# A change to a kernel

A Trainium2 kernel in Tile. Each change is traced through the code before it is run; then its result is given, and at the end why.

## The inputs

From the reference program:

~~~python
D_MODEL = 1024
BATCH = 1
SEQ = 1024
DEPTH = 2
GRID_W = 64
CTX_LEN = 256
N_MIXERS = 2
HEAD_DIM = 64
NORM_EPS = 1e-6
ATTN_SCALE = HEAD_DIM ** -0.5
A_HEADS = 16
A_KV_HEADS = 4
A_GROUP = A_HEADS // A_KV_HEADS
A_WIDTH = A_HEADS * HEAD_DIM
A_KV_WIDTH = A_KV_HEADS * HEAD_DIM
A_IN = 2 * A_WIDTH + 2 * A_KV_WIDTH
ROPE_THETA = 10000.0
ROPE_AXIS_DIM = HEAD_DIM // 2
ROPE_HALF = ROPE_AXIS_DIM // 2
Q_BLOCK = 128
B_HEADS = 16
B_WIDTH = B_HEADS * HEAD_DIM
B_IN = 4 * B_WIDTH
WIN_R = 8
WIN_C = 16
N_A_LAYERS = (DEPTH + N_MIXERS - 1) // N_MIXERS
N_B_LAYERS = DEPTH // N_MIXERS
kernel_name = "hybrid_gqa_natten_prefix_dit"
_drawn_inputs = setup_inputs
def setup_inputs(seed: int = 0) -> dict:
    key = jax.random.key(seed)
    ks = jax.random.split(key, 20)
    f32 = jnp.float32
    d = D_MODEL
    nrm = lambda k, shp, s: (jax.random.normal(k, shp, f32) * s)
    return {
        "x": nrm(ks[0], (BATCH, SEQ, d), 1.0),
        "c": nrm(ks[1], (BATCH, d), 1.0),
        "ctx": nrm(ks[2], (BATCH, CTX_LEN, d), 1.0),
        "c_ctx": nrm(ks[3], (d,), 1.0),
        "norm_g": 1.0 + nrm(ks[4], (DEPTH, d), 0.02),
        "w_mod": nrm(ks[5], (DEPTH, d, 3 * d), 0.5 * d ** -0.5),
        "b_mod": nrm(ks[6], (DEPTH, 3 * d), 0.01),
        "a_w_in": nrm(ks[7], (N_A_LAYERS, d, A_IN), d ** -0.5),
        "a_q_norm_g": 1.0 + nrm(ks[8], (N_A_LAYERS, HEAD_DIM), 0.02),
        "a_k_norm_g": 1.0 + nrm(ks[9], (N_A_LAYERS, HEAD_DIM), 0.02),
        "a_w_out": nrm(ks[10], (N_A_LAYERS, A_WIDTH, d), A_WIDTH ** -0.5),
        "b_w_in": nrm(ks[11], (N_B_LAYERS, d, B_IN), d ** -0.5),
        "b_rpb": nrm(ks[12], (N_B_LAYERS, B_HEADS, 2 * WIN_R - 1, 2 * WIN_C - 1), 0.02),
        "b_w_out": nrm(ks[13], (N_B_LAYERS, B_WIDTH, d), B_WIDTH ** -0.5),
        "final_norm_g": 1.0 + nrm(ks[14], (d,), 0.02),
    }
def setup_inputs(seed=0):
    import zlib
    import numpy as np
    out = dict(_drawn_inputs(seed))
    spreads = {}
    factors = {'ctx': 3.171,
     'norm_g': 8.0,
     'b_mod': 8.0,
     'a_q_norm_g': 8.0,
     'a_k_norm_g': 8.0,
     'b_rpb': 59.029,
     'final_norm_g': 8.337}
    for name, (base, spread) in spreads.items():
        noise = np.random.default_rng([zlib.crc32(name.encode()), seed]).standard_normal(out[name].shape)
        drawn = base * np.exp(spread * noise) if base else spread * noise
        out[name] = __import__('jax').numpy.asarray(drawn.astype(out[name].dtype))
    for name, factor in factors.items():
        out[name] = (out[name] * factor).astype(out[name].dtype)
    return out
~~~

## The kernel

This version passes the check below. Parts that the changes do not touch are left out, as marked.

~~~python
from contextlib import ExitStack
import numpy as np
import concourse.bass as bass
import concourse.tile as tile
from concourse import mybir
from concourse.masks import make_identity
from concourse._compat import with_exitstack
F32 = mybir.dt.float32
F16 = mybir.dt.float16
BF16 = mybir.dt.bfloat16
AF = mybir.ActivationFunctionType
ALU = mybir.AluOpType
AX = mybir.AxisListType
PSUM = bass.MemoryType.PSUM
DRAM = bass.MemoryType.DRAM
P = 128
D = 1024
KT = D // P
NX = 8
NC = 2
NT = NX + NC
TOK = NT * P
HD = 64
NH = 16
NKV = 4
EPS = 1e-6
WS = 32.0
CSH = 3.0
NEG = -1.0e30
GW, GR = 64, 16
def timeline(items):
    live = [[g, float(a), (float(b) - a) / tot, 0.0] for g, a, b, tot in items]
    while live:
        it = min(live, key=lambda e: e[1] + e[2] * e[3])
        try:
            c = next(it[0])
            it[3] += c
            yield c
        except StopIteration:
            live.remove(it)
def once(f):
    f()
    yield 1.0
def run_all(g):
    for _ in g:
        pass
@with_exitstack
def trunk_kernel(ctx, tc, x, cx, cc, norm_g, b_cols, sel_c, w_mod, b_mod, a_w_in, a_qg, a_kg, a_w_out,
                 b_w_in, rpb, rpbf, b_w_out, fin_g, cos_t, sin_t, mask_q, mask_k, out):
    nc = tc.nc
    V, S, G, T, DM = nc.vector, nc.scalar, nc.gpsimd, nc.tensor, nc.sync
    main = ctx.enter_context(tc.tile_pool(name="main", bufs=1))
    com = ctx.enter_context(tc.tile_pool(name="com", bufs=2))
    dram = ctx.enter_context(tc.tile_pool(name="dram", bufs=1, space=DRAM))
    psum = ctx.enter_context(tc.tile_pool(name="psum", bufs=2, space=PSUM))
    def ps_pj(name, dt=F32, shape=(P, 512)):
        return psum.tile(list(shape), dt, name=name, tag="pj", bufs=2)
    def ps_mx(name, dt=F32, shape=(P, 512)):
        return psum.tile(list(shape), dt, name=name, tag="mx", bufs=2)
    def ps_st(name):
        return psum.tile([P, 512], F32, name=name, tag="st", bufs=2)
    def ps_pv(name):
        return psum.tile([P, 2, 129], F32, name=name, tag="pv", bufs=2)
    start_order = ExitStack()
    start_order.enter_context(tc.manual_schedule(engines={mybir.EngineType.SP}))
    idf = main.tile([P, P], F32, name="idf")
    make_identity(nc, idf)
    id16 = main.tile([P, P], F16, name="id16")
    V.tensor_copy(id16, idf)
    mhalf = main.tile([P, 8], F32, name="mhalf")
    V.memset(mhalf, -0.5)
    cct = main.tile([P, 2 * KT], F32, name="cct")
    DM.dma_start(cct, cc)
    cth = main.tile([P, 2 * KT], F32, name="cth")
    S.activation(cth, cct, AF.Tanh, scale=0.5)
    s2 = main.tile([P, KT, 32], F32, name="s2")
    G.memset(s2, 0.0)
    V.scalar_tensor_tensor(s2[:, :, 0:2], cth.rearrange("p (a b) -> p a b", b=2), 1.0,
                           cct.rearrange("p (a b) -> p a b", b=2), op0=ALU.add, op1=ALU.mult)
    sel = main.tile([P, 2], F32, name="sel")
    DM.dma_start(sel, sel_c)
    ng = main.tile([P, 2, KT], F32, name="ng")
    DM.dma_start(ng, norm_g)
    bsc = main.tile([P, 2, 2, KT], F32, name="bsc")
    DM.dma_start(bsc, b_cols)
    gb = main.tile([P, 2, KT], F32, name="gb")
    V.scalar_tensor_tensor(gb.rearrange("p a b -> p (a b)"), bsc[:, 1].rearrange("p a b -> p (a b)"), 1.0,
                           ng.rearrange("p a b -> p (a b)"), op0=ALU.add, op1=ALU.mult)
    hg = main.tile([P, 2, KT], F32, name="hg")
    V.tensor_scalar_mul(hg, ng, 0.5)
    acol = [main.tile([P, KT, 2], F32, name=f"acol{l}") for l in range(2)]
    scol = [main.tile([P, KT, 2], F32, name=f"scol{l}") for l in range(2)]
    gate_d = dram.tile([2, 2, D], F32, name="gate_d")
    def mod_cols(l, kt, pool=None):
        if pool is not None:
            tiles = []
            for j in range(2):
                wm = pool.tile([P, 4, 2, P], F32, name=f"wm{l}{kt}{j}", tag="wm", bufs=7)
# ... lines 99 to 102 left out
        else:
            tiles = []
            for j in range(KT // 2):
                st = com.tile([P, 2, 2, P], F32, name=f"wm{l}{kt}{j}", tag="stage", bufs=4)
# ... lines 107 to 113 left out
        row = ap.tile([P, 2, P], F32, name=f"mrow{l}{kt}", tag="mrow", bufs=1)
# ... lines 115 to 118 left out
        V.tensor_scalar(acol[l][:, kt, :], pc[:, 1, :], hg[:, l, kt:kt + 1], gb[:, l, kt:kt + 1], op0=ALU.mult,
                        op1=ALU.add)
        V.tensor_scalar(scol[l][:, kt, :], pc[:, 0, :], 0.5, bsc[:, 0, l, kt:kt + 1], op0=ALU.mult, op1=ALU.add)
    def mod_gates(l):
        ps = ps_mx(f"pmg{l}")
        for step in range(KT // 2):
            for j in range(4):
                kt, n = 2 * step + j // 2, j % 2
                st = com.tile([P, 512], F32, name=f"wg{l}{step}{j}", tag="stage", bufs=4)
                DM.dma_start(st, w_mod[l, kt * P:(kt + 1) * P, 2 * D + n * 512:2 * D + n * 512 + 512])
                T.matmul(ps[32 * j:32 * j + 2, :], s2[:, kt, 0:2], st, start=step == 0, stop=step == KT // 2 - 1)
            yield 910
        for j in range(2):
            row = ap.tile([2, 512], F32, name=f"row{l}{j}", tag="row", bufs=2)
            DM.dma_start(row, b_mod[l:l + 1, 2 * D + j * 512:2 * D + j * 512 + 512].broadcast_to([2, 512]))
            for i in range(2):
                V.scalar_tensor_tensor(row, ps[64 * i + 32 * j:64 * i + 32 * j + 2, :], 0.5, row, op0=ALU.mult,
                                       op1=ALU.add)
            V.tensor_scalar_mul(row, row, 1.0 / WS)
            DM.dma_start(gate_d[l, :, j * 512:j * 512 + 512], row)
        yield 100
    def rstd_from(pool, ss, n, mul, add, tag):
        ms = pool.tile([P, 8], F32, name="ms_" + tag, tag="ms" + tag, bufs=2)
        V.tensor_scalar(ms[:, 0:n], ss, mul, add, op0=ALU.mult, op1=ALU.add)
        rs = pool.tile([P, 8], F32, name="rs_" + tag, tag="rs" + tag, bufs=2)
        G.tensor_tensor(rs[:, 0:n], ms[:, 0:n], mhalf[:, 0:n], op=ALU.pow)
        return rs
    def ln_tile(pool, xt, l, s, hi, lo, c0, nm):
        jk = pool.tile([P, D], BF16, name="xj" + nm, tag="xj", bufs=1)
        ss = pool.tile([P, 1], F32, name="lss" + nm, tag="lss", bufs=2)
        S.activation(jk, xt, AF.Square, accum_out=ss)
        rs = rstd_from(pool, ss, 1, 1.0 / D, EPS, "ln")
        V.tensor_scalar_mul(xt, xt, rs[:, 0:1])
        for hf in range(2):
# ... lines 153 to 156 left out
            tf = pool.tile([P, 4, P], F32, name=f"tf{nm}{hf}", tag="tf", bufs=2)
# ... lines 158 to 165 left out
    def load_w(wt, src_ap, kt0, nk, width, nm):
        st = com.tile([P, 512], F32, name="ws" + nm, tag="stage", bufs=4)
        ins = src_ap(st)
        h = wt[:, 0, kt0:kt0 + nk, :].rearrange("p a b -> p (a b)")
        o = wt[:, 1, kt0:kt0 + nk, :].rearrange("p a b -> p (a b)")
        S.activation(h, st, AF.Copy, scale=WS)
        V.scalar_tensor_tensor(o, st, WS, h, op0=ALU.mult, op1=ALU.subtract)
        return ins
    def proj24(ps_out, lhs, rhs):
        n = 0
        for kt in range(KT):
            for a, b in ((0, 0), (0, 1), (1, 0)):
                T.matmul(ps_out, lhs(a, kt), rhs(b, kt), start=n == 0, stop=n == 3 * KT - 1)
                n += 1
    x_hi = main.tile([P, KT, NX * P], F16, name="x_hi", tag="X0")
    x_lo = main.tile([P, KT, NX * P], F16, name="x_lo", tag="X1")
    xstage = [main.tile([P, 4, D], F32, name=f"xstage{j}", tag=f"Y{j}") for j in range(2)]
    tc.swap_default_side()
    ypool = ExitStack()
    yp = ypool.enter_context(tc.tile_pool(name="yp", bufs=1))
    oc_hi = yp.tile([P, KT, NC * P], F16, name="oc_hi")
    oc_lo = yp.tile([P, KT, NC * P], F16, name="oc_lo")
    tc.swap_default_side()
    apool = ExitStack()
    ap = apool.enter_context(tc.tile_pool(name="apool", bufs=1))
    xc_hi = ap.tile([P, KT, NC * P], F16, name="xc_hi")
    xc_lo = ap.tile([P, KT, NC * P], F16, name="xc_lo")
    k1 = ap.tile([P, NKV, TOK], F16, name="k1")
    k2 = ap.tile([P, NKV, TOK], F16, name="k2")
    v1 = ap.tile([P, NT, NKV, 129], F16, name="v1")
    G.memset(k2[64:65], 1.0)
    G.memset(v1[:, :, :, 64:65], 2.0 * WS * WS)
    gcq = ap.tile([P, NX, HD], F32, name="gcq")
    gsq = ap.tile([P, NX, HD], F32, name="gsq")
    gcol = ap.tile([P, HD], F32, name="gq")
    gks = ap.tile([P, HD], F32, name="gk")
    def hA(part, kt, t):
        if t < NX:
            return (x_hi, x_lo)[part][:, kt, t * P:(t + 1) * P]
        return (xc_hi, xc_lo)[part][:, kt, (t - NX) * P:(t - NX + 1) * P]
    def norm_rope_split(pool, psv, nt, nh, t0, gc, gs, gplain, nm):
        n = nt * nh
        qn = pool.tile([P, 4, HD], F32, name="qn" + nm, tag="qb", bufs=2)
        S.copy(qn, psv)
        sq = pool.tile([P, 4, HD], F32, name="sq" + nm, tag="qa", bufs=2)
        G.tensor_tensor(sq, qn, qn, op=ALU.mult)
        ss = pool.tile([P, 4], F32, name="qss" + nm, tag="qss", bufs=2)
        V.tensor_reduce(ss, sq, axis=AX.X, op=ALU.add)
        rs = rstd_from(pool, ss, n, 1.0 / HD, EPS * WS * WS, "q")
        V.tensor_tensor(qn, qn, rs[:, 0:n].unsqueeze(2).broadcast_to([P, n, HD]), op=ALU.mult)
        t1 = pool.tile([P, 4, HD], F32, name="t1" + nm, tag="qa", bufs=2)
        q16 = pool.tile([P, 4, 2, HD], F16, name="q16" + nm, tag="q16", bufs=2)
        if t0 < NX:
            t2 = pool.tile([P, 4, HD], F32, name="t2" + nm, tag="qc", bufs=2)
# ... lines 220 to 234 left out
    lp = lpool.enter_context(tc.tile_pool(name="lpool", bufs=1))
    gck = lp.tile([P, NX, HD], F32, name="gck")
    gsk = lp.tile([P, NX, HD], F32, name="gsk")
    wkv = lp.tile([P, 2, KT, 512], F16, name="wkv")
    def a_src(kt0, nk, ncol):
        starts = ncol
        wd = 512 // (nk * len(starts))
        step = starts[1] - starts[0] if len(starts) > 1 else wd
        def f(st):
            for j in range(nk):
                a = a_w_in[(kt0 + j) * P:(kt0 + j + 1) * P, starts[0]:starts[0] + 1]
                src = bass.AP(a.tensor, a.offset, [[2560, P], [step, len(starts)], [1, wd]])
                ins = DM.dma_start(st[:, j * (512 // nk):(j + 1) * (512 // nk)].rearrange("p (r c) -> p r c", c=wd),
                                   src)
            return ins
        return f
    ct = lp.tile([P, NX, HD], F32, name="ct")
    sn = lp.tile([P, NX, HD], F32, name="sn")
    def load_tables():
        DM.dma_start(ct, cos_t)
        DM.dma_start(sn, sin_t)
        DM.dma_start(gcol, a_qg[0:1, :].broadcast_to([P, HD]))
        DM.dma_start(gks, a_kg[0:1, :].broadcast_to([P, HD]))
        V.tensor_scalar_mul(gcol, gcol, HD ** -0.5)
        for g, c_, s_ in ((gks, gck, gsk), (gcol, gcq, gsq)):
            gv = g.unsqueeze(1).broadcast_to([P, NX, HD])
            G.tensor_tensor(c_, ct, gv, op=ALU.mult)
            G.tensor_tensor(s_, sn, gv, op=ALU.mult)
    xts = {}
    def ln_pre(t):
        xt = xstage[t // 4][:, t % 4] if t < NX else lp.tile([P, D], F32, name=f"xt{t}", tag="xt", bufs=2)
        DM.dma_start(xt, x[t * P:(t + 1) * P, :] if t < NX else cx[(t - NX) * P:(t - NX + 1) * P, :])
        jk = lp.tile([P, D], BF16, name=f"xj{t}", tag="xj", bufs=1)
        ss = lp.tile([P, 1], F32, name=f"xss{t}", tag="lss", bufs=2)
        S.activation(jk, xt, AF.Square, accum_out=ss)
        rs = rstd_from(lp, ss, 1, 1.0 / D, EPS, "ln")
        V.tensor_scalar_mul(xt, xt, rs[:, 0:1])
        xts[t] = xt
    def h_kt(t0, n, kt):
        s, hi, lo, c0 = (0, x_hi, x_lo, t0 * P) if t0 < NX else (1, xc_hi, xc_lo, 0)
        ps = ps_pj(f"pl{t0}{kt}", shape=(P, n, P))
        for j in range(n):
            T.transpose(ps[:, j, :], xts[t0 + j][:, kt * P:(kt + 1) * P], idf)
        tf = lp.tile([P, 4, P], F32, name=f"tf{t0}{kt}", tag="tf", bufs=2)
        S.activation(tf[:, 0:n], ps, AF.Identity, scale=acol[0][:, kt, s:s + 1], bias=scol[0][:, kt, s:s + 1])
        c = slice(c0, c0 + n * P)
        tv = tf[:, 0:n].rearrange("p a b -> p (a b)")
        V.tensor_copy(hi[:, kt, c], tv)
        V.tensor_tensor(lo[:, kt, c], tv, hi[:, kt, c], op=ALU.subtract)
    def kv_mm(ps, t, kt):
        for n, (a, b) in enumerate(((0, 0), (0, 1), (1, 0))):
            T.matmul(ps, hA(a, kt, t), wkv[:, b, kt, :], start=kt == 0 and n == 0, stop=kt == KT - 1 and n == 2)
# ... lines 287 to 299 left out
    def ps_kv(t):
        tag = "st" if t % 4 < 2 else "pv"
        return psum.tile([P, 512], F32, name=f"pkv{t}", tag=tag, bufs=2)
# ... lines 303 to 306 left out
    for kt in range(KT):
# ... lines 308 to 320 left out
    for kt in range(KT):
# ... lines 322 to 326 left out
        for kt in range(KT):
# ... lines 328 to 333 left out
    o_hi = main.tile([P, KT, NX * P], F16, name="oa_hi", tag="Y0")
    o_lo = main.tile([P, KT, NX * P], F16, name="oa_lo", tag="Y1")
    apool2 = ExitStack()
    aq = apool2.enter_context(tc.tile_pool(name="aq", bufs=2))
    apool3 = ExitStack()
    aj = apool3.enter_context(tc.tile_pool(name="aj", bufs=2))
    NPAIR = NH // 2
# ... lines 341 to 344 left out
    def a_load(u):
        wa[u] = aj.tile([P, 2, KT, 256], F16, name=f"wa{u}", tag="wa", bufs=2)
        for j in range(KT // 2):
            ins = load_w(wa[u], a_src(2 * j, 2, [u * P, 1536 + u * P]), 2 * j, 2, 256, f"a{u}{j}")
            if u == 3:
                hold["dma"] = ins.ins
            yield 1.0
    def a_proj(u, at):
        q16s = {}
        def mm(b):
            wt = wa[u]
            pt_ = b // 2
            if b % 2 == 0:
                n = PTN[pt_]
                pairs[(u, pt_)] = tuple(
                    aq.tile([P, 2, n * P], F16, name=f"{w}{u}{pt_}", tag=f"{w}{pt_}", bufs=2) for w in ("q1", "q2")
                ) + (aq.tile([P, n, P], F32, name=f"sz{u}{pt_}", tag=f"sz{pt_}", bufs=2),
                     [aq.tile([P, 4, 3], F32, name=f"mxp{u}{pt_}{i}", tag=f"mxp{i}", bufs=3) for i in range(2)])
            sz = pairs[(u, pt_)][2]
            ps = ps_pj(f"pa{u}{b}", shape=(P, 2, 2, P))
            for i in range(2):
# ... lines 366 to 375 left out
            th = aj.tile([P, 2 * P], F32, name=f"th{u}{b}", tag="th", bufs=2)
            zf = ps[:, 1].rearrange("p t f -> p (t f)")
            S.activation(th, zf, AF.Tanh, scale=0.5 / WS)
            o = 2 * (b % 2)
            V.scalar_tensor_tensor(sz[:, o:o + 2].rearrange("p t f -> p (t f)"), th, 1.0, zf, op0=ALU.add,
                                   op1=ALU.mult)
        def post(b):
            q1, q2 = pairs[(u, b // 2)][0:2]
            pt = ps_mx(f"pqt{u}{b}", dt=F16, shape=(P, 4, P))
            for j in range(4):
                T.transpose(pt[:, j, :], q16s[b][:, j].rearrange("p a d -> p (a d)"), id16)
            c = slice((b % 2) * 256, (b % 2) * 256 + 256)
            S.copy(q1[:, :, c].rearrange("p h (t q) -> p h t q", q=P), pt.rearrange("p (t h) q -> p h t q", h=2))
            V.tensor_copy(q2[0:64, :, c], q1[0:64, :, c])
            yield 220
        def mgen(b):
            q1, _, _, mxs = pairs[(u, b // 2)]
            g = u // 2
            for i in range(2):
                if b < NX // 2:
                    for t in (2 * (b % 2), 2 * (b % 2) + 1):
                        for ch in range(2):
                            pm = ps_mx(f"pm{u}{b}{i}{t}{ch}")
                            T.matmul(pm, q1[0:64, i, t * P:(t + 1) * P], k1[0:64, g, ch * 512:(ch + 1) * 512],
                                     start=True, stop=True)
                            V.tensor_reduce(mxs[i][:, t, ch:ch + 1], pm, axis=AX.X, op=ALU.max)
                            yield 220
                pm = ps_mx(f"pmc{u}{b}{i}", shape=(P, 2, 256))
                t0 = 2 * (b % 2)
                for j in range(2):
                    T.matmul(pm[:, j, :], q1[0:64, i, (t0 + j) * P:(t0 + j + 1) * P], k1[0:64, g, NX * P:TOK],
                             start=True, stop=True)
                V.tensor_reduce(mxs[i][:, t0:t0 + 2, 2], pm, axis=AX.X, op=ALU.max)
                yield 220
        def rows(pt_):
            q2, mxs = pairs[(u, pt_)][1], pairs[(u, pt_)][3]
            n = PTN[pt_]
            for i in range(2):
                if pt_ < 2:
                    mx = aq.tile([P, 4], F32, name=f"mx{u}{pt_}{i}", tag="mxa", bufs=2)
# ... lines 416 to 418 left out
                nm16 = aq.tile([P, 4], F16, name=f"nm{u}{pt_}{i}", tag="nm", bufs=2)
                V.tensor_scalar(nm16[:, 0:n], mx[:, 0:n], -1.0, CSH, op0=ALU.mult, op1=ALU.add)
                put_rows(nm16, q2, i, n, f"{u}{pt_}{i}")
                yield 200
        items = []
        for b in range(NT // 2):
            v = at + 0.2 * b
            items.append((mm(b), v, v + 0.2, 5120))
            items.append((post(b), v + 0.29, v + 0.30, 220))
            m = 2200 if b < 4 else 440
            items.append((mgen(b), v + 0.31, v + 0.31 + 0.2 * m / 2200, m))
            if b in (1, 3, 4):
                v += 0.52 if b < 4 else 0.36
                items.append((rows(b // 2), v, v + 0.02, 400))
        return items
    def put_rows(nm16, q2, i, ntile, nm):
        for c0 in range(0, ntile, 4):
            n = min(4, ntile - c0)
            pr = ps_mx(f"pr{nm}{c0}")
            for j in range(n):
                T.matmul(pr[64:65, j * P:(j + 1) * P], nm16[:, c0 + j:c0 + j + 1], id16, start=True, stop=True)
            S.copy(q2[64:65, i, c0 * P:(c0 + n) * P], pr[64:65, 0:n * P])
    def o_evict(pool, pv, og, ot, sz, t0, i, nm):
        oc = pool.tile([P, 2, HD], F32, name="oc" + nm, tag="oc", bufs=2)
        S.copy(oc, pv[:, :, 65:129])
        rs = pool.tile([P, 2], F32, name="ors" + nm, tag="ors", bufs=2)
        V.reciprocal(rs, pv[:, :, 64])
        V.tensor_tensor(oc, pv[:, :, 0:HD], oc, op=ALU.add)
        for t in range(2):
            V.scalar_tensor_tensor(og[:, ot + t, i * HD:(i + 1) * HD], oc[:, t], rs[:, t:t + 1],
                                   sz[:, t0 + t, i * HD:(i + 1) * HD], op0=ALU.mult, op1=ALU.mult)
    nsplit = [0]
    def p_split(hi, lo, p32, every=7):
        nsplit[0] += 1
        eng = V if nsplit[0] % every == 0 else G
        eng.tensor_tensor(lo, p32, hi, op=ALU.subtract)
    def pv_mm(pvs, hi, lo, rhs_hl, rhs_h, n, first, last):
        for t in range(n):
            o = pvs[t // 2]
            T.matmul(o[:, t % 2, :], hi[:, t * P:(t + 1) * P], rhs_hl, start=first and t % 2 == 0, stop=False)
            T.matmul(o[:, t % 2, 0:65], lo[:, t * P:(t + 1) * P], rhs_h, start=False, stop=last and t % 2 == 1)
    def o_out(og, n, hi, lo, u, c0, nm):
        po = psum.tile([P, 4, P], F32, name="po" + nm, tag="pv", bufs=2)
        for t in range(n):
            T.transpose(po[:, t, :], og[:, t, :], idf)
        c = slice(c0, c0 + n * P)
        pf = po[:, 0:n].rearrange("p t q -> p (t q)")
        S.copy(hi[:, u, c], pf)
        V.tensor_tensor(lo[:, u, c], pf, hi[:, u, c], op=ALU.subtract)
    og_t = {}
    def a_att(u, pt_):
        q1, q2, sz, _ = pairs[(u, pt_)]
        g = u // 2
        n = PTN[pt_]
        pend = []
        def flush(lag):
            while len(pend) > lag:
                pend.pop(0)()
        def p_tiles(st, nm):
            ph = aq.tile([P, 512], F16, name="ph" + nm, tag="ph", bufs=5)
            S.activation(ph, st, AF.Exp)
            p32 = aq.tile([P, 512], F32, name="pf" + nm, tag="pf", bufs=3)
            S.activation(p32, st, AF.Exp)
            pl = aq.tile([P, 512], F16, name="pl" + nm, tag="pl", bufs=5)
            p_split(ph, pl, p32, 7 if u < 7 else 2)
            return ph, pl
        og = aq.tile([P, 4, P], F32, name=f"og{u}{pt_}", tag="og", bufs=2)
        for i in range(2):
            pvs = [ps_pv(f"pv{u}{i}{pt_}{j}") for j in range(n // 2)]
            if pt_ < 2:
                for kt in range(NT):
                    st = ps_st(f"st{u}{i}{pt_}{kt}")
                    kc = slice(kt * P, (kt + 1) * P)
                    T.matmul(st, k1[:, g, kc], q1[:, i, :], start=True, stop=False)
                    T.matmul(st, k2[0:65, g, kc], q2[0:65, i, :], start=False, stop=True)
                    ph, pl = p_tiles(st, f"{u}{i}{pt_}{kt}")
                    pend.append(lambda pvs=pvs, ph=ph, pl=pl, kt=kt: pv_mm(
                        pvs, ph, pl, v1[:, kt, g, :], v1[:, kt, g, 0:65], 4, kt == 0, kt == NT - 1))
                    flush(3)
                    yield 800
            else:
                st = ps_st(f"stc{u}{i}")
                for j in range(2):
                    kc = slice((NX + j) * P, (NX + j + 1) * P)
                    o = st[:, j * 256:(j + 1) * 256]
                    T.matmul(o, k1[:, g, kc], q1[:, i, :], start=True, stop=False)
                    T.matmul(o, k2[0:65, g, kc], q2[0:65, i, :], start=False, stop=True)
                ph, pl = p_tiles(st, f"c{u}{i}")
                def cpv(pvs=pvs, ph=ph, pl=pl):
                    for j in range(2):
                        c = slice(j * 256, (j + 1) * 256)
                        pv_mm(pvs, ph[:, c], pl[:, c], v1[:, NX + j, g, :], v1[:, NX + j, g, 0:65], 2, j == 0, j == 1)
                pend.append(cpv)
                yield 800
            def fin(pvs=pvs, i=i):
                for j, pv in enumerate(pvs):
                    o_evict(aq, pv, og, 2 * j, sz, 2 * j, i, f"{u}{i}{pt_}{j}")
                if i == 1:
                    if pt_ < 2:
                        o_out(og, 4, o_hi, o_lo, u, pt_ * 512, f"{u}{pt_}")
                    else:
                        o_out(og, 2, oc_hi, oc_lo, u, 0, f"{u}c")
            pend.append(fin)
        flush(0)
        yield 800
    wout = {}
    def load_wout(src, nm):
        ws = []
        wout[nm] = ws
        for hf in range(2):
            w = main.tile([P, 2, KT, 512], F16, name=f"wo{nm}{hf}", tag=f"X{hf}")
            ws.append(w)
            for kt in range(KT):
                def f(st, kt=kt, hf=hf):
                    DM.dma_start(st, src[kt * P:(kt + 1) * P, hf * 512:(hf + 1) * 512])
                load_w(w, f, kt, 1, 512, f"o{nm}{kt}{hf}")
                yield 100
    run_all(a_load(0))
    PSH = 0.47
    AT = [u - (0.75, 0.75, 0.75, 0.75, 0.82, 0.95, 1.1, 1.3)[u] for u in range(NPAIR)]
    items = []
    for u in range(NPAIR):
        if u < NPAIR - 2:
            w = ((0, u, u + PSH, 16800), (1, u + PSH, u + 2 * PSH, 16800), (2, u + 2 * PSH, u + 1, 2400))
        else:
            v = 0.5 * (u - NPAIR + 2)
            w = ((0, 6 + v, 6.5 + v, 16800), (1, 7 + v, 7.47 + v, 16800), (2, 7.47 + v, 7.5 + v, 2400))
        for pt_, v0, v1_, c in w:
            items.append((a_att(u, pt_), v0, v1_, c))
        items += a_proj(u, AT[u])
        if u:
            items.append((a_load(u), AT[u - 1] + 0.05, AT[u - 1] + 0.5, 4))
    items.append((mod_gates(0), 0.1, 0.4, 3740))
    items.append((mod_gates(1), 1.1, 1.4, 3740))
    for kt in range(KT):
        v = 2.1 + 0.5 * kt + (0.0 if kt % 2 == 0 else -0.1)
        items.append((once(lambda kt=kt: mod_cols(1, kt)), v, v + 0.01, 1))
    opool = ExitStack()
    x1_d = dram.tile([NX * P, D], F32, name="x1_d")
    gts, x1s, ops = {}, {}, {}
    def open_out():
        apool3.close()
        tc.swap_default_side()
        ops["op"] = opool.enter_context(tc.tile_pool(name="opool", bufs=1))
        tc.swap_default_side()
    def a_out(t, halves=(0, 1), tag="st"):
        op = ops["op"]
        s = 0 if t < NX else 1
        if s not in gts:
            gts[s] = op.tile([P, D], F32, name=f"gt{s}", tag="gt", bufs=1)
            DM.dma_start(gts[s], gate_d[0, s:s + 1, :].broadcast_to([P, D]))
        if t not in x1s:
            xt = op.tile([P, D], F32, name=f"xr{t}", tag="xt", bufs=1 if t < 4 else 1)
            DM.dma_start(xt, x[t * P:(t + 1) * P, :] if t < NX else cx[(t - NX) * P:(t - NX + 1) * P, :])
            x1s[t] = (op.tile([P, D], F32, name=f"x1{t}", tag="x1", bufs=4), xt)
        x1, xt = x1s[t]
        oh, ol = (o_hi, o_lo) if t < NX else (oc_hi, oc_lo)
        c = slice(t * P, (t + 1) * P) if t < NX else slice((t - NX) * P, (t - NX + 1) * P)
        for hf in halves:
            ps = psum.tile([P, 512], F32, name=f"poa{t}{hf}", tag=tag, bufs=2)
            hc = slice(hf * 512, (hf + 1) * 512)
            w = wout["a"][hf]
            n = 0
            for kt in range(KT):
                for a, b in ((0, 0), (0, 1), (1, 0)):
                    T.matmul(ps, (oh, ol)[a][:, kt, c], w[:, b, kt, :], start=n == 0, stop=n == 3 * KT - 1)
                    n += 1
                yield 640
            V.tensor_tensor(x1[:, hc], ps, gts[s][:, hc], op=ALU.mult)
            G.tensor_tensor(x1[:, hc], x1[:, hc], xt[:, hc], op=ALU.add)
        if t < NX and halves[-1] == 1:
            DM.dma_start(x1_d[t * P:(t + 1) * P, :], x1)
    items.append((load_wout(a_w_out, "a"), 6.85, 7.0, 1600))
    items.append((once(open_out), 7.01, 7.02, 1))
    for t in range(4):
        items.append((a_out(t, tag="pj"), 7.1 + 0.25 * t, 7.35 + 0.25 * t, 10240))
    run_all(timeline(items))
    apool2.close()
    apool.close()
    bpool = ctx.enter_context(tc.tile_pool(name="bpool", bufs=1))
    hb_hi = bpool.tile([P, KT, TOK], F16, name="hb_hi")
    hb_lo = bpool.tile([P, KT, TOK], F16, name="hb_lo")
    tc.swap_default_side()
    lnpool = ExitStack()
    lnp = lnpool.enter_context(tc.tile_pool(name="lnpool", bufs=1))
    tc.swap_default_side()
    def b_ln(t):
        yield from ln_tile(lnp, x1s[t][0], 1, 0 if t < NX else 1, hb_hi, hb_lo, t * P, f"b{t}")
    for step in ("l0", "l1", "o4", "l2", "l3", "o5", "l4", "o6", "l5", "o7", "l6", "o80", "o90", "l7", "o81", "l8",
                 "o91", "l9"):
        t = int(step[1])
        if step[0] == "l":
            run_all(b_ln(t))
        elif len(step) == 2:
            run_all(a_out(t))
        else:
            run_all(a_out(t, (int(step[2]),), "st" if t == 8 else "pv"))
    lnpool.close()
    opool.close()
    ypool.close()
    bl = ctx.enter_context(tc.tile_pool(name="bl", bufs=1))
    tc.swap_default_side()
    bq = ctx.enter_context(tc.tile_pool(name="bq", bufs=2))
    mq = bl.tile([P, 5, P], BF16, name="mq")
    mk = bl.tile([P, 5, P], BF16, name="mk")
    DM.dma_start(mq, mask_q)
    DM.dma_start(mk, mask_k)
    ob_hi = main.tile([P, KT, NX * P], F16, name="ob_hi", tag="Y0")
    ob_lo = main.tile([P, KT, NX * P], F16, name="ob_lo", tag="Y1")
    toe = []
    for nm, src in (("q", rpb), ("k", rpbf)):
        td = dram.tile([GR, NH, 31, GR], F32, name="toe" + nm)
        with tc.issue_after(hold["dma"]):
            for r in range(GR):
                a = bass.AP(src.tensor, src.offset + 15 - r, [[31 * 31, NH], [31, 31], [1, GR]])
                DM.dma_start(td[r], a)
        toe.append(td)
    bpairs = {}
    tabs = {}
    hb = (hb_hi, hb_lo)
    def b_table(h, w):
        td, mk_, nm = ((toe[0], mq, "q"), (toe[1], mk, "k"))[w]
        tb = bl.tile([P, 5, P], F32, name=f"tb{nm}{h}", tag="tb" + nm, bufs=2)
        tabs[(h, w)] = tb
        flat = tb[:, 1:4].rearrange("p a b -> p (a b)")
        for c in range(8):
            DM.dma_start(flat[c * GR:(c + 1) * GR, :],
                         td[:, h].rearrange("r e k -> r (e k)")[:, (7 - c) * GR:(7 - c) * GR + 384])
        G.tensor_tensor(tb[:, 0], tb[:, 1], mk_[:, 0], op=ALU.add)
        G.tensor_tensor(tb[:, 4], tb[:, 3], mk_[:, 4], op=ALU.add)
        G.tensor_tensor(tb[:, 1:4], tb[:, 1:4], mk_[:, 1:4], op=ALU.add)
    wb = {}
    def b_load(u):
        wb[u] = main.tile([P, 2, KT, 512], F16, name=f"wb{u}", tag=f"X{u % 2}")
        for kt in range(KT):
            def src(st, kt=kt):
                a = b_w_in[kt * P:(kt + 1) * P, u * P:u * P + 1]
                DM.dma_start(st.rearrange("p (r c) -> p r c", c=P),
                             bass.AP(a.tensor, a.offset, [[4 * D, P], [D, 4], [1, P]]))
            load_w(wb[u], src, kt, 1, 512, f"b{u}{kt}")
            yield 1.0
    def b_qk(u):
        wt = wb[u]
        q1 = bq.tile([P, 2, NX * P], F16, name=f"bq1{u}", tag="q1")
        q2 = bq.tile([P, 2, NX * P], F16, name=f"bq2{u}", tag="q2")
        k1_ = bq.tile([P, 2, TOK], F16, name=f"bk1{u}", tag="k1")
        k2_ = bq.tile([P, 2, TOK], F16, name=f"bk2{u}", tag="k2")
        v1_ = bq.tile([P, NT, 2, 129], F16, name=f"bv1{u}", tag="v1")
        sz = bq.tile([P, NX, P], F32, name=f"bsz{u}", tag="sz")
        bpairs[u] = (q1, q2, k1_, k2_, v1_, sz)
        G.memset(k2_[64:65], 1.0)
        G.memset(v1_[:, :, :, 64:65], 2.0 * WS * WS)
        for which in range(2):
            for c0, n in ((0, 512), (512, 512)) + (((1024, 256),) if which else ()):
# ... lines 673 to 681 left out
                for i in range(2):
                    src = ps[i * 64:(i + 1) * 64, 0:n]
                    cs = slice(c0, c0 + n)
                    if which == 0:
                        sc = HD ** -0.5 / WS
# ... lines 687 to 695 left out
    def b_vz(u):
        wt = wb[u]
        v1_, sz = bpairs[u][4:6]
        for b in range(NT // 2):
            ps = ps_pj(f"pvz{u}{b}", shape=(P, 2, 2, P))
# ... lines 701 to 714 left out
            for j in range(2):
                vv = ps[:, 0, j].rearrange("p (h d) -> p h d", d=HD)
                S.copy(v1_[:, 2 * b + j, :, 0:HD], vv)
                V.tensor_tensor(v1_[:, 2 * b + j, :, 65:129], vv, v1_[:, 2 * b + j, :, 0:HD], op=ALU.subtract)
            if b < NX // 2:
                th = bq.tile([P, 2 * P], F32, name=f"bth{u}{b}", tag="th", bufs=1)
                zf = ps[:, 1].rearrange("p t f -> p (t f)")
                S.activation(th, zf, AF.Tanh, scale=0.5 / WS)
                V.scalar_tensor_tensor(sz[:, 2 * b:2 * b + 2].rearrange("p t f -> p (t f)"), th, 1.0, zf,
                                       op0=ALU.add, op1=ALU.mult)
    def b_max(u, i):
        q1, q2, k1_, k2_, v1_, sz = bpairs[u]
        tq = tabs[(2 * u + i, 0)]
        mn = bl.tile([P, NX], F32, name=f"bmn{u}{i}", tag="bmn", bufs=2)
        mc = bl.tile([P, NX], F32, name=f"bmc{u}{i}", tag="bmc", bufs=2)
        for t in range(NX):
# ... lines 731 to 736 left out
            jk = bl.tile([P, 3, P], BF16, name=f"jk{u}{i}{t}", tag="jk", bufs=1)
            V.tensor_tensor_reduce(jk[:, 0:n], pm[:, 0:n], tsel, op0=ALU.add, op1=ALU.max, scale=1.0,
                                   scalar=-3.0e38, accum_out=mn[:, t:t + 1])
            yield 170
# ... lines 741 to 747 left out
        V.tensor_tensor(mn, mn, mc, op=ALU.max)
        nm16 = bl.tile([P, NX], F16, name=f"bnm{u}{i}", tag="bnm", bufs=2)
        V.tensor_scalar(nm16, mn, -1.0, CSH, op0=ALU.mult, op1=ALU.add)
        put_rows(nm16, q2, i, NX, f"b{u}{i}")
        yield 300
    def b_att(u, i):
        q1, q2, k1_, k2_, v1_, sz = bpairs[u]
        tk = tabs[(2 * u + i, 1)]
        pend = []
        def flush(lag):
            while len(pend) > lag:
                pend.pop(0)()
        def s_block(kt, qc, n, nm):
            st = ps_st(nm)
            kc = slice(kt * P, (kt + 1) * P)
            T.matmul(st[:, 0:n], k1_[:, i, kc], q1[:, i, qc], start=True, stop=False)
            T.matmul(st[:, 0:n], k2_[0:65, i, kc], q2[0:65, i, qc], start=False, stop=True)
            return st
        pn = {}
        for hf in range(2):
            pvs = [ps_pv(f"bpv{u}{i}{hf}{j}") for j in range(2)]
            if i == 0:
                og_t[hf] = bl.tile([P, 4, P], F32, name=f"bog{u}{hf}", tag=f"og{hf}", bufs=1)
            og = og_t[hf]
            for j in range(2):
                st = s_block(NX + j, slice(hf * 512, (hf + 1) * 512), 512, f"bsc{u}{i}{hf}{j}")
                nm = f"{u}{i}{hf}{j}"
                ch = bl.tile([P, 512], F16, name="bch" + nm, tag="ch", bufs=2)
                S.activation(ch, st, AF.Exp)
                cf = bl.tile([P, 512], F32, name="bcf" + nm, tag="cf", bufs=2)
                S.activation(cf, st, AF.Exp)
                cl = bl.tile([P, 512], F16, name="bcl" + nm, tag="cl", bufs=2)
                p_split(ch, cl, cf)
                pend.append(lambda pvs=pvs, ch=ch, cl=cl, j=j: pv_mm(
                    pvs, ch, cl, v1_[:, NX + j, i, :], v1_[:, NX + j, i, 0:65], 4, j == 0, False))
                flush(2)
                yield 850
            for kt in (range(0, 5) if hf == 0 else range(5, 8)):
                lo_, hi_ = max(0, kt - 1), min(NX, kt + 2)
                m = hi_ - lo_
                n = m * P
                st = s_block(kt, slice(lo_ * P, hi_ * P), n, f"bsn{u}{i}{kt}")
                nm = f"{u}{i}{kt}"
                pb = bl.tile([P, 3, P], F32, name="bpn" + nm, tag="pn", bufs=2)
                sv = st[:, 0:n].rearrange("p (a b) -> p a b", b=P)
                if kt == 0:
                    V.tensor_tensor(pb[:, 0:2], sv, tk[:, 2:4], op=ALU.add)
                elif kt == 1:
                    V.tensor_tensor(pb[:, 0:3:2], sv[:, 0:3:2], tk[:, 0:4:3], op=ALU.add)
                    V.tensor_tensor(pb[:, 1], sv[:, 1], tk[:, 2], op=ALU.add)
                elif kt == 6:
                    V.tensor_tensor(pb[:, 0:3:2], sv[:, 0:3:2], tk[:, 1:5:3], op=ALU.add)
                    V.tensor_tensor(pb[:, 1], sv[:, 1], tk[:, 2], op=ALU.add)
                elif kt == 7:
                    V.tensor_tensor(pb[:, 0:2], sv, tk[:, 1:3], op=ALU.add)
                else:
                    V.tensor_tensor(pb, sv, tk[:, 1:4], op=ALU.add)
                ph = bl.tile([P, 3, P], F16, name="bph" + nm, tag="pnh", bufs=5)
                S.activation(ph[:, 0:m], pb[:, 0:m], AF.Exp)
                S.activation(pb[:, 0:m], pb[:, 0:m], AF.Exp)
                pl = bl.tile([P, 3, P], F16, name="bpl" + nm, tag="pnl", bufs=5)
                p_split(ph[:, 0:m], pl[:, 0:m], pb[:, 0:m])
                pn[kt] = (ph, pl, lo_)
                yield 320
            def fin(pvs=pvs, og=og, hf=hf):
                for j in range(2):
                    t0 = hf * 4 + 2 * j
                    todo = [(kt, t) for kt in range(NX) for t in range(2) if abs(kt - (t0 + t)) <= 1]
                    for x_, (kt, t) in enumerate(todo):
                        ph, pl, l_ = pn[kt]
                        b_ = t0 + t - l_
                        T.matmul(pvs[j][:, t, :], ph[:, b_, :], v1_[:, kt, i, :], start=False, stop=False)
                        T.matmul(pvs[j][:, t, 0:65], pl[:, b_, :], v1_[:, kt, i, 0:65], start=False,
                                 stop=x_ == len(todo) - 1)
                    o_evict(bl, pvs[j], og, 2 * j, sz, t0, i, f"b{u}{i}{hf}{j}")
                if i == 1:
                    o_out(og, 4, ob_hi, ob_lo, u, hf * 512, f"b{u}{hf}")
            pend.append(fin)
        flush(0)
        yield 2000
    C_QK, C_VZ, C_BM = 40 * 640 - 8 * 320, 8 * 10 * 320 * 3 // 3, 8 * 170 + 4 * 220 + 300
    def b_proj(u):
        return timeline([(b_qk(u), 0, 0.47, 23040), (b_vz(u), 0.47, 1, 25600),
                         (b_max(u, 0), 0.53, 0.76, C_BM), (b_max(u, 1), 0.76, 0.99, C_BM)])
    C_BP = 23040 + 25600 + 2 * C_BM
    C_BA = 4 * 850 + 8 * 320 + 2000
# ... lines 834 to 836 left out
    run_all(timeline([(b_proj(0), 0, 1, C_BP), (b_load(1), 0.2, 0.6, 8),
                      (once(lambda: b_table(0, 1)), 0.8, 0.9, 1), (once(lambda: b_table(1, 1)), 0.85, 0.9, 1)]))
    items = []
    for u in range(NPAIR):
        items.append((b_att(u, 0), u, u + 0.5, C_BA))
        items.append((b_att(u, 1), u + 0.5, u + 1, C_BA))
        if u + 1 < NPAIR:
            items.append((b_proj(u + 1), u - (0.08 if u else 0), u + 0.92, C_BP))
            for i in range(2):
                h = 2 * (u + 1) + i
                items.append((once(lambda h=h: b_table(h, 0)), u + 0.05 + 0.03 * i, u + 1, 1))
                items.append((once(lambda h=h: b_table(h, 1)), u + (0.55, 1.01)[i], u + 2, 1))
        if u + 2 < NPAIR:
            items.append((b_load(u + 2), u + 0.02, u + 0.45, 8))
    items.append((load_wout(b_w_out, "b"), 7.0, 7.5, 800))
    run_all(timeline(items))
    fp = bl
    g1 = bq.tile([P, D], F32, name="g1", tag="sz")
    DM.dma_start(g1, gate_d[1, 0:1, :].broadcast_to([P, D]))
    fg = bq.tile([P, D], F32, name="fg", tag="sz")
    DM.dma_start(fg, fin_g.broadcast_to([P, D]))
    for t in range(NX):
        xt = bq.tile([P, D], F32, name=f"xf{t}", tag="k1")
        DM.dma_start(xt, x1_d[t * P:(t + 1) * P, :])
        x2 = bq.tile([P, D], F32, name=f"x2{t}", tag="k2")
        c = slice(t * P, (t + 1) * P)
        for hf in range(2):
            ps = ps_st(f"pob{t}{hf}")
            hc = slice(hf * 512, (hf + 1) * 512)
            proj24(ps, lambda a, kt: (ob_hi, ob_lo)[a][:, kt, c], lambda b, kt: wout["b"][hf][:, b, kt, :])
            V.tensor_tensor(x2[:, hc], ps, g1[:, hc], op=ALU.mult)
            G.tensor_tensor(x2[:, hc], x2[:, hc], xt[:, hc], op=ALU.add)
        ot = bq.tile([P, D], F32, name=f"ot{t}", tag="v1")
        ss = fp.tile([P, 1], F32, name=f"fss{t}", tag="fss", bufs=2)
        S.activation(ot, x2, AF.Square, accum_out=ss)
        rs = rstd_from(fp, ss, 1, 1.0 / D, EPS, "fin")
        V.scalar_tensor_tensor(ot, x2, rs[:, 0:1], fg, op0=ALU.mult, op1=ALU.mult)
        DM.dma_start(out[t * P:(t + 1) * P, :], ot)
def _tables():
    idx = np.arange(GW * GR)
# ... lines 877 to 901 left out
    m = lambda b: np.where(b, 0.0, NEG).astype(ml_dtypes.bfloat16)
    return lay(c64), lay(s64), m(q), m(k)
def kernel(**inputs):
    import concourse.bacc as _bacc
# ... lines 906 to 936 left out
    for name, a in arrs.items():
        a = np.ascontiguousarray(a)
        arrays[f"in_{name}"] = a
        args.append(nc.dram_tensor(f"in_{name}", a.shape, _mybir.dt.from_np(a.dtype), kind="ExternalInput").ap())
    args.append(nc.dram_tensor("out_0", (GR * GW, D), _mybir.dt.float32, kind="ExternalOutput").ap())
# ... lines 942 to 947 left out
~~~

## The check

Each version is built for the chip and then run in the instruction-level simulator with its race detector on. The run must end, and the outputs must be finite and agree with the reference within bounds. A version can fail by a data race, a semaphore race, a deadlock, NaN or inf, wrong values, a read of memory that it has not written, or a refusal by the build. The simulator fills memory that was never written with NaN and refuses most reads of bytes that still belong to an earlier tile. Tile gives a tile its slot at its first write; tiles of one tag take their slots in the order in which the code first writes them, while other ready work may be reordered; a deadlock over slots is found when the kernel is built.

## Change 1, to the kernel above

~~~diff
--- before.py
+++ after.py
@@ -544,7 +544,7 @@
             v = 0.5 * (u - NPAIR + 2)
             w = ((0, 6 + v, 6.5 + v, 16800), (1, 7 + v, 7.47 + v, 16800), (2, 7.47 + v, 7.5 + v, 2400))
         for pt_, v0, v1_, c in w:
-            items.append((a_att(u, pt_), v0, v1_, c))
+            items.append((a_att(u, pt_), v0 - 0.05, v1_ - 0.05, c))
         items += a_proj(u, AT[u])
         if u:
             items.append((a_load(u), AT[u - 1] + 0.05, AT[u - 1] + 0.5, 4))
~~~

### Trace

1. The diff has one hunk with one changed line. `a_att(u, pt_)` items get the window `v0 - 0.05 .. v1_ - 0.05` instead of `v0 .. v1_`. No tile, tag, shape, bank or index changes. What moves is the emission order of attention code against `a_proj`, `a_load`, `mod_gates`, `mod_cols`, `load_wout`, `open_out` and `a_out`. The buffers concerned are `q1`, `q2`, `sz`, PSUM tags "st" and "pv", and `o_hi`/`o_lo`.

2. `timeline` always advances the item with the smallest `a + slope * progress`. Emission order is program order, and the dependency tracking works from it: a read emitted before a write becomes an earlier reader, not a consumer.

3. Projection times: `AT` is u-0.75 for u=0..3, then 3.18, 4.05, 4.9, 5.7. In `a_proj`, `v = at + 0.2 * b` is reset at each b. For b=1, `mgen` covers at+0.51 to at+0.71, then `v += 0.52` puts `rows(0)` at at+0.72 to at+0.74. For b=3, `rows(1)` starts at at+1.12. For b=4, `rows(2)` starts at at+1.16.

4. Does `a_att(0, 0)` still follow `rows(0)`? At u=0, at=-0.75 and `rows(0)` has window -0.03 to -0.01. Before the change attention began at 0.0, after both heads of `rows`. Now it begins at -0.05. `post(0)` is at -0.46, `post(1)` at -0.26, and the last maximum of `mgen(1)` is emitted at key -0.06. Those still precede attention, but the key -0.05 wins over -0.03.

5. First trip of `a_att(0, 0)`, i=0, kt=0: `T.matmul(st, k1[:, g, kc], q1[:, i, :], ...)`, then `T.matmul(st, k2[0:65, g, kc], q2[0:65, i, :], ...)`. The second reads partitions 0 to 64 of `q2`. Then `yield 800` advances the key by 0.47*800/16800 = 0.0224, to -0.0276.

6. Who writes partition 64 of `q2` before that? `post` writes `V.tensor_copy(q2[0:64, :, c], ...)`, partitions 0 to 63 only. The write of partition 64 is `S.copy(q2[64:65, i, c0 * P:(c0 + n) * P], pr[64:65, 0:n * P])` in `put_rows`, reached from `rows`. The memset of row 64 is on `k2`, not `q2`. Parts of `a_proj` and `rows` are left out; no printed line gives another writer.

7. The key of `rows(0)` is -0.03, less than -0.0276, so head 0's row is emitted after the matmul that needed it and before the next attention trip. It becomes a write-after-read. For head 0, kt=0, the read gets bytes that the current `q2` tile never had written; kt=1 onward reads the proper row. Head 1's row comes at -0.02, long before i=1.

8. What are those bytes? `q2` received its slot when `post(0)` wrote partitions 0 to 63. Partition 64 of the slot is unwritten by this tile. Pool `aq` is opened after the `lpool` work; the closing of `lpool` is in left-out lines, so whether the bytes are an old `lpool` tile's or virgin cannot be fixed. Old bytes mean a refused read. Virgin bytes are NaN.

9. Do u=1..3 repeat it? `rows(0)` is at u-0.03 and attention at u-0.05, so yes. For u=4, `rows(0)` is at 3.90 against 3.95; u=5: 4.77 against 4.95; u=6: 5.62 against 5.95. For u=7 attention (7,0) is at 6.45 and the two `rows` steps have keys 6.42 and 6.43. These hold.

10. Other query blocks: `rows(1)` for u=0..3 is at u+0.37 with attention at u+0.42. `rows(2)` is at u+0.41 against u+0.89. Those close on the numbers.

11. Could the changed order instead form a slot cycle at build? The early matmul needs "st" and existing `q1`, `q2`. `put_rows` uses "mx", and its copy waits only for the early matmul. No printed wait leads back, so no cycle.

12. Output side: `a_out` for t=0..3 starts at 7.1 and reads pt_ 0 columns; (7,0) now ends at 6.95, earlier than before. `load_wout` at 6.85 follows u=7 projections, whose last `mm` ends at 6.7. Both close.

13. Weighing: the fault of steps 5 to 7 is fixed in emission order, so every schedule has it, and it arises at the first attention block. The likely first report is a read of partition 64 of `q2` before any write, in a reused slot region. NaN in `st` is the second possibility if the bytes are virgin and the read is allowed. The forecast is a failure by reading unwritten or foreign bytes.

Verdict before the run: it reads memory that it has not written, or goes out of bounds (chance of passing: 3 in 100).

### Result

The version read memory that it had not written, or went out of bounds.

~~~text
RuntimeError: Attempt to read data for sbuf tensor q200_1206 (id: 225) accessed memory that's potentially conflicting with
  - wkv_127 (line 238, id: 38)
~~~

## Trying a fix

Steps 4 to 8 found this. `q200` is `q2` for u=0, block 0, numbered 1206 (id 225); its unwritten partition 64 still belongs to `wkv_127` (line 238, id 38). For u=0..3 both `rows(0)` steps must precede u-0.05, after the `mgen(1)` reductions.

~~~diff
--- before.py
+++ after.py
@@ -536,5 +536,5 @@
     run_all(a_load(0))
     PSH = 0.47
-    AT = [u - (0.75, 0.75, 0.75, 0.75, 0.82, 0.95, 1.1, 1.3)[u] for u in range(NPAIR)]
+    AT = [u - (0.8, 0.8, 0.8, 0.8, 0.82, 0.95, 1.1, 1.3)[u] for u in range(NPAIR)]
     items = []
     for u in range(NPAIR):
~~~

For u=0..3 the two `rows(0)` steps move to u-0.08 and u-0.07, before attention at u-0.05, and the projection steps keep their mutual distances. Units 4 to 7 already lead. `a_load` shifts along, so `wa` reuse holds. The remaining risk is the changed interleaving with `mod_gates` and `mod_cols`, partly left out, and near ties between successive `mm` items; two "pj" slots should carry those. Passing is likely. Chance of passing: 90 in 100.

The patched version passed the check.

The run confirms that `rows(0)` ahead of attention clears the refused read; a chip run was not made. The patch cures the fault: row 64 is now written before its first reader. It keeps every shifted attention window, but gives up the smaller distance to projection for u=0..3. The try says that both `rows(0)` steps must precede u-0.05, which is stricter than needed: only the step for head 0 must, since head 1's row is first read at i=1, about 0.22 after the attention starts. By the printed keys, units 4 to 7 need no mending.

## Why change 1 failed

The deciding rule, from the code and the message, is that a read must be emitted after the write that supplies it; otherwise the later write is merely ordered behind the read. Before the change the attention key 0 protected these lines for u=0, since both `rows(0)` steps came at -0.03 and -0.02.

A chip would be harmed too (not run). Row 64 multiplies `k2[64:65]` = 1.0, so in pair u=0 leftover weight bytes replace the `CSH` minus maximum shift for the first key block of the first head (i=0), which distorts its softmax. By the same keys the first head of pairs u=1..3 would also read partition 64 before its row is written.

The trace in hindsight. The forecast was right. Steps 4 to 7 decided it, and their keys recount correctly. Step 11 is false where it says "its copy waits only for the early matmul": the copy also reads `pr[64:65]`, so it waits for the `pr` matmul and, through it, `nm16`. No cycle follows from that. Step 8 rested on the unprinted closing of `lpool` and left old bytes or virgin bytes open; the message settles it as `wkv`, an `lp` tile. Step 6 rested partly on left-out lines of `a_proj` and `rows`; the refused read and the pass of the patched version fit its claim that partition 64 had no earlier writer. The repeats at u=1..3 in step 9 recount correctly, but no run shows them separately.

To carry over. When a change shifts windows in a key-ordered emission schedule, compute the consumer's first key and the key of every producer of its operand, including the one that writes a single extra partition such as `q2[64:65]`. A margin of 0.03 does not survive a shift of 0.05.
